# A change to a kernel

A Trainium2 kernel in Tile. Each change is traced through the code before it is run; then its result is given, and at the end why.

## The inputs

From the reference program:

~~~python
D_MODEL = 1024
BATCH = 1
SEQ = 256
DEPTH = 2
A_HEADS = 8
A_HEAD_DIM = 64
IDX_HEADS = 8
IDX_DIM = 64
TOPK_MAX = 256
B_HEADS = 8
Q_RANK = 256
KV_RANK = 128
NOPE_DIM = 64
ROPE_DIM = 32
V_DIM = 64
ROPE_THETA = 10000.0
NUM_BUCKETS = 32
MAX_DISTANCE = 128
D_FF = 2816
CONV_WIDTH = 3
Q_BLOCK = 128
LN_EPS = 1e-5
RMS_EPS = 1e-6
DEEPNORM_ALPHA = (2 * DEPTH) ** 0.25
DEEPNORM_BETA = (8 * DEPTH) ** -0.25
A_WIDTH = A_HEADS * A_HEAD_DIM
B_WIDTH = B_HEADS * V_DIM
SPLIT_SIZES = (A_WIDTH, A_WIDTH, A_WIDTH, IDX_HEADS * IDX_DIM, IDX_DIM, IDX_HEADS,
               Q_RANK, KV_RANK, ROPE_DIM, D_MODEL, D_MODEL)
IN_WIDTH = sum(SPLIT_SIZES)
kernel_name = "hybrid_dsa_mla_convffn_deepnorm"
~~~

The reference program's inputs, by name, type and shape:

~~~text
x: float32 [1, 256, 1024]
c: float32 [1, 1024]
positions: int32 [1, 256]
rel_bias: float32 [32, 8]
w_ada: float32 [2, 1024, 6144]
b_ada: float32 [2, 6144]
w_in: float32 [2, 1024, 4584]
q_norm_g: float32 [2, 256]
w_uq: float32 [2, 256, 768]
kv_norm_g: float32 [2, 128]
w_ukv: float32 [2, 128, 1024]
w_branch_a: float32 [2, 512, 1024]
w_branch_b: float32 [2, 512, 1024]
w_out: float32 [2, 1024, 1024]
ln1_g: float32 [2, 1024]
ln1_b: float32 [2, 1024]
w_up: float32 [2, 1024, 5632]
conv_w: float32 [2, 3, 5632]
conv_b: float32 [2, 5632]
w_down: float32 [2, 2816, 1024]
ln2_g: float32 [2, 1024]
ln2_b: float32 [2, 1024]
~~~

## The kernel

This version passes the check below. Parts that the changes do not touch are left out, as marked.

~~~python
import math
from contextlib import ExitStack, nullcontext
import numpy as np
import concourse.bass as bass
import concourse.tile as tile
from concourse import mybir
F32 = mybir.dt.float32
F32R = mybir.dt.float32r
BF = mybir.dt.bfloat16
I32 = mybir.dt.int32
AF = mybir.ActivationFunctionType
OP = mybir.AluOpType
AX = mybir.AxisListType
P = 128
D = 1024
T = 256
L = 2
KD = D // P
HEADS = 8
FF = 2816
NFF = FF // P
TOPK = T // 4
ALPHA = float((2 * L) ** 0.25)
LN_EPS = 1e-5
RMS_EPS = 1e-6
NEG = -3.0e38
TAKEN = -3.4e38
BIG = 1.0e30
G1 = 12
NATIVE = 3
ADA0 = ((0,), (1,), (2,), (3,), (4,), (5,), (6,), (7,))
SIGNS = 8
AHEAD, RAW, NHI, NLO = 3, 4, 4, 4
WV = (1, 1, 2, 1, 1, 1, 1, 1)
ORD = 0
GATES = (3, 2)
OUTV = (3, 7)
KRT = 1
X0 = 2
LAG0, LAG1, LAG2 = 5, 4, 1
CUTS = {("ada", 0, 8): (1024,), ("g1", 0, 0): (512,)}
G2 = 8
UPAIRS = NFF - G2 // 2
V_BADA, V_QG, V_KVG, V_L1G, V_L1B, V_L2G, V_L2B, V_CW, V_CB = 0, 48, 50, 51, 59, 67, 75, 83, 215
VL = 259
V_R, V_RP = L * VL, L * VL + 8
NVEC = L * VL + 16
C_ID, C_TRI, C_LO, C_FRQ, C_PH, C_SG = 0, 128, 256, 257, 258, 260
NCST = 261
QA, KA, VA, IQ, IK, IW, CQ, CKV, KR, GA, GB = 0, 512, 1024, 1536, 2048, 2112, 2120, 2376, 2504, 2536, 3560
def _units():
    out = []
    def gap(w, which):
        if which in GAPS:
            w.append((("adap",) + GAPS[which], "adap", 2048))
    for l in range(L):
# ... lines 57 to 62 left out
        for i in range(2):
            w.append((("qa", l, i), "w", 2048))
        w.append((("uq", l), "w", 2048))
        w.append((("ukv", l), "w", 1024))
# ... lines 67 to 89 left out
        ada = _ada_after(l)
        for key, kind, width in w:
            out.append((key, kind, width))
            for a in ada.pop(key, ()):
                out.append((("ada",) + a, "ada", 2048))
        assert not ada, ada
    return out
GAPS = {("ln1", 0): (1, 8), ("ln2", 0): (1, 40), ("ln1", 1): (1, 44)}
def _ada_after(l):
    out = {}
    for (layer, n), key in zip(_ada_list(), ADA_AT):
        if key[1] == l:
            out.setdefault(key, []).append((layer, n, n + 1))
    return out
def _ada_list():
    r = [(0, n) for n in range(16, 48, 2)] + [(1, n) for n in range(0, 48, 2)]
    return [x for x in r if x not in GAPS.values()]
ADA_AT = [
    ("va", 0, 1), ("gb", 0, 1), ("gb", 0, 2), ("gb", 0, 2), ("gb", 0, 2), ("gb", 0, 3), ("gb", 0, 3), ("gb", 0, 3),
    ("wb", 0, 0), ("wb", 0, 0), ("wb", 0, 0), ("wb", 0, 0), ("wa", 0, 0), ("wo", 0, 0), ("wo", 0, 3), ("upp", 0, 8),
    ("dn", 0, 0, 2), ("dn", 0, 1, 0), ("dn", 0, 1, 1), ("dn", 0, 1, 1), ("dn", 0, 1, 2), ("dn", 0, 2, 0),
    ("dn", 0, 3, 0), ("g1", 1, 0), ("g1", 1, 3), ("g1", 1, 5), ("g1", 1, 7), ("ga", 1, 2), ("gb", 1, 1), ("gb", 1, 2),
    ("gb", 1, 2), ("wb", 1, 1), ("wa", 1, 0), ("wa", 1, 1), ("wo", 1, 0), ("upp", 1, 15), ("dn", 1, 2, 1),
]
def _build(nc, tc, ctx, stream, xt, cbc, ctr, posl, vecs, cst, outp, dbg=None):
    cp = ctx.enter_context(tc.tile_pool(name="cp", bufs=1))
    wp = ctx.enter_context(tc.tile_pool(name="wp", bufs=1))
    ap_ = ctx.enter_context(tc.tile_pool(name="ap", bufs=1))
    pp = ctx.enter_context(tc.tile_pool(name="pp", bufs=1, space=bass.MemoryType.PSUM))
    V, S, PE = nc.vector, nc.scalar, nc.tensor
    def big(tag, name, dt=F32, shape=(P, 4, T)):
        return ap_.tile(list(shape), dt, name=name, tag=tag)
    def bank(tag, name):
        return pp.tile([P, 512], F32, name=name, tag=tag, bufs={"mm": 3, "at": 4, "st": 1}[tag])
    pos_i = wp.tile([P, 64 + T], I32, name="pos_i", tag="cv", bufs=4)
    vec = cp.tile([P, NVEC], F32, name="vec")
    cs = cp.tile([P, NCST], F32, name="cs")
    cb = cp.tile([P, D], F32, name="cb")
    XA = cp.tile([P, KD, T], F32, name="XA")
    XB = cp.tile([P, KD, T], F32, name="XB")
    crow = XA[0:1, 0:4].rearrange("p a b -> p (a b)")
    onerow = cp.tile([1, P], F32, name="onerow")
    ct = cp.tile([P, KD], F32, name="ct")
    nc.sync.dma_start(crow, cbc)
    V.memset(onerow, 1.0)
    def vcol(l, off, n=1):
        return vec[:, l * VL + off:l * VL + off + n]
    units = _units()
    offs, items, first = [], [], {}
    o = 0
    for u, (key, kind, width) in enumerate(units):
        offs.append(o)
        o += P * width
        first[key] = len(items)
        for c in range(0, width, 1024):
            items.append((u, c, min(1024, width - c)))
    uidx = {u[0]: i for i, u in enumerate(units)}
    hf0 = {}
    raws, split = {}, {}
    state = {"dma": 0, "item": 0, "lo": None}
    mod = [cp.tile([P, 48], F32, name=f"mod{l}") for l in range(L)]
    def after(x):
        return tc.issue_after(x.ins) if x is not None else nullcontext()
    def load(upto):
        while state["dma"] <= min(upto, len(units) - 1):
            u = state["dma"]
            if units[u][0][:2] == ("g1", 0):
                k = units[u][0][2]
                k0, k1 = (0, 1) if k == 0 else (k, k + 2) if k % 2 else (0, 0)
                if k1:
                    k1 = min(k1, KD)
                    nc.sync.dma_start(XB[:, k0:k1], xt[:, k0:k1])
            if units[u][0] == ("qa", 0, 0):
                nc.sync.dma_start(ct, ctr)
                S.activation(ct, ct, AF.Silu)
# ... lines 165 to 170 left out
            t = wp.tile([P, 2048], F32, name=f"raw{u}", tag="raw", bufs=RAW)
            w = units[u][2]
            src = stream[offs[u]:offs[u] + P * w].rearrange("(p w) -> p w", w=w)
            cuts = CUTS.get(units[u][0][:3], ())
            for c, e in zip((0,) + cuts, cuts + (w,)):
                nc.sync.dma_start(t[:, c:e], src[:, c:e])
            if u == 0:
                nc.sync.dma_start(vec[:, :V_QG], vecs[:, :V_QG])
            raws[u] = t
            state["dma"] += 1
    def emit_item(i):
        u, c, n = items[i]
        key, kind, width = units[u]
        load(u)
        raw = raws[u]
        if kind == "adap":
            pass
        elif kind == "ada":
            l, j = key[1], key[2 + c // 1024]
            with after(state["lo"]):
                V.scalar_tensor_tensor(out=raw[:, c:c + D], in0=raw[:, c:c + D], scalar=1.0, in1=cb, op0=OP.mult, op1=OP.mult,
                                       accum_out=mod[l][:, j:j + 1])
            j0 = key[2]
            if key[3] != j0 + 1:
# ... lines 195 to 197 left out
        else:
            hi = wp.tile([P, 1024], F32R, name=f"hi{i}", tag="whi", bufs=NHI)
            lo = wp.tile([P, 1024], F32R, name=f"lo{i}", tag="wlo", bufs=NLO)
            if key[0] == "g1" and key[1] == 0 and c:
                n -= NATIVE * P
            cuts = tuple(x - c for x in CUTS.get(key, ()) if c < x < c + n)
            for a, e in zip((0,) + cuts, cuts + (n,)):
                S.activation(hi[:, a:e], raw[:, c + a:c + e], AF.Copy)
                x = V.tensor_sub(lo[:, a:e], raw[:, c + a:c + e], hi[:, a:e].bitcast(F32))
# ... lines 207 to 210 left out
    def gap_fill(which, after):
# ... lines 212 to 217 left out
        with tc.issue_after(after.ins):
            for k in range(KD):
                PE.matmul(b[:, :T], ct[:, k:k + 1].to_broadcast([P, P]), raw[:, k * T:(k + 1) * T],
                          start=(k == 0), stop=(k == KD - 1))
        sc = wp.tile([P, P], F32, name=f"adapx{l}{j}", tag="mt", bufs=1)
        for n in range(2):
            V.scalar_tensor_tensor(out=sc, in0=b[:, n * P:(n + 1) * P], scalar=1.0, in1=ident, op0=OP.mult, op1=OP.mult,
                                   accum_out=mod[l][:, j + n:j + n + 1])
        V.tensor_add(mod[l][:, j:j + 2], mod[l][:, j:j + 2], vcol(l, V_BADA + j, 2))
    def advance(i):
        while state["item"] <= min(i, len(items) - 1):
            emit_item(state["item"])
            state["item"] += 1
    def ahead(i, n):
        while n > 0 and i + 1 < len(items):
            i += 1
            if units[items[i][0]][1] == "w":
                n -= 1
        return i
    def get(key, part=0):
        i = first[key] + part
        advance(ahead(i, AHEAD))
        return split[i]
    def mm3(out, whl, xhl, wcol, xsl, start, stop, passes=(0, 1, 2)):
        for p in passes:
            PE.matmul(out, whl[p // 2][:, wcol], xhl[p % 2][xsl], start=start and p == 0, stop=stop and p == 2,
                      skip_group_check=True)
    load(0)
    for h in range(2):
        b = bank("at", f"cb{h}")
        PE.matmul(b, onerow, crow[:, h * 512:(h + 1) * 512], start=True, stop=True)
        S.activation(cb[:, h * 512:(h + 1) * 512], b, AF.Silu)
    load(RAW - 1)
    V.tensor_scalar_add(vcol(0, V_BADA + 8, 8), vcol(0, V_BADA + 8, 8), 1.0)
    V.tensor_scalar_add(vcol(0, V_BADA + 32, 8), vcol(0, V_BADA + 32, 8), 1.0)
    ident = cs[:, C_ID:C_ID + P]
    ones1k = cp.tile([P, P], F32, name="ones1k")
    ones256 = cp.tile([P, P], F32, name="ones256")
    identb = cp.tile([P, P], BF, name="identb")
    future = cp.tile([P, 384], F32, name="future")
    trib = cp.tile([P, P], BF, name="trib")
    rope = cp.tile([P, T], F32, name="rope")
    biast = cp.tile([P, HEADS, 384], F32, name="biast")
    def consts():
        for o in (8, 32):
            V.tensor_scalar_add(vcol(1, V_BADA + o, 8), vcol(1, V_BADA + o, 8), 1.0)
        V.memset(ones1k, 1.0 / 1024)
        V.memset(ones256, 1.0 / 256)
        V.tensor_copy(identb, ident)
        tri = cs[:, C_TRI:C_TRI + P]
        V.memset(future[:, P:2 * P], 0.0)
        for c in (0, 2 * P):
            V.tensor_scalar(future[:, c:c + P], tri, -1.0, NEG, OP.add, OP.mult)
        V.tensor_scalar(trib, tri, -1.0, BIG, OP.add, OP.mult)
    posf = wp.tile([P, 64 + T], F32, name="posf", tag="pr", bufs=5)
    def rope_table():
        ang = wp.tile([P, T], F32, name="ang", tag="pr", bufs=5)
        kk = wp.tile([P, T], F32, name="kk", tag="rsA", bufs=1)
        V.tensor_scalar_mul(ang, posf[:, 64:], cs[:, C_FRQ:C_FRQ + 1])
        V.tensor_scalar(kk, ang, 1.0 / (2 * math.pi), cs[:, C_PH + 1:C_PH + 2], OP.mult, OP.add)
        V.tensor_scalar_add(kk, kk, 12582912.0)
        V.tensor_scalar_add(kk, kk, -12582912.0)
        c1 = 6.28125
        c2 = float(np.float32(np.round((2 * math.pi - c1) * 2 ** 20) / 2 ** 20))
        c3 = float(np.float32(2 * math.pi - c1 - c2))
        for c in (c1, c2, c3):
            V.scalar_tensor_tensor(ang, kk, -c, ang, OP.mult, OP.add)
        V.tensor_scalar_add(ang, ang, cs[:, C_PH:C_PH + 1])
        V.tensor_scalar(ang, ang, 3.141592, -3.141592, OP.min, OP.max)
        S.activation(rope, ang, AF.Sin)
    dparts = [cp.tile([P, 32], BF, name=f"dp{j}") for j in range(3)]
    thr = cp.tile([P, 64], F32, name="thr")
    def bias_prep():
        V.tensor_copy(posf, pos_i)
        V.tensor_scalar(thr, posf[:, :64], cs[:, C_LO:C_LO + 1], -1.0, OP.add, OP.mult)
        V.tensor_scalar_add(thr, thr, 0.5)
        rest = cp.tile([P, HEADS], F32, name="drest")
        part = cp.tile([P, HEADS], BF, name="dpart")
        V.tensor_scalar_mul(rest, vec[:, V_R:V_R + 8], 0.5)
        V.scalar_tensor_tensor(rest, vec[:, V_RP:V_RP + 8], cs[:, C_SG:C_SG + 1], rest, OP.mult, OP.add)
        for j in range(3):
            V.memset(dparts[j], 0.0)
# ... lines 300 to 304 left out
    steps = [ap_.tile([P, 8, T], BF, name=f"step{j}", tag=t) for j, t in enumerate(("q0", "q1", "k0", "k1"))]
    steps += [ap_.tile([P, 16, P], BF, name=f"step{j + 4}", tag=t) for j, t in enumerate(("va", "vb"))]
    blocks = [0]
    def bias_rest():
        for g in range(KD * SIGNS, 64):
            bias_signs(g)
            if g % 4 == 3:
                yield
        while blocks[0] < 6:
            bias_block(blocks[0])
            blocks[0] += 1
            yield
    def bias_signs(g):
        st = steps[g // 8][:, g % 8] if g < 32 else steps[4 + (g - 32) // 16][:, g % 16]
        S.activation(st, posf[:, 64 + (0 if g < 32 else P):], AF.Sign, bias=thr[:, g:g + 1])
    def bias_block(n):
        sb, half, q = ((0, 0, 0), (0, 0, 1), (0, 1, 0), (0, 1, 1), (1, 0, 1), (1, 1, 1))[n]
        b = bank("st", f"bb{n}")
        for gl in range(16):
            g = sb * 32 + half * 16 + gl
            st = steps[g // 8][:, g % 8, q * P:(q + 1) * P] if g < 32 else steps[4 + (g - 32) // 16][:, g % 16]
            for j in range(3):
                PE.matmul(b[:, gl * 32:gl * 32 + 32], st, dparts[j], start=(gl == 0 and j == 0), stop=(j == 2),
                          skip_group_check=True)
        o = (0 if q == 0 else P) + sb * P + half * 64
        S.activation(biast[:, :, o:o + 64].rearrange("p h s -> p s h"), b.rearrange("p (s h) -> p s h", h=HEADS), AF.Copy)
    tmp_n = [0]
    def tmp(tag, shape=(P, T), dt=F32, bufs=2):
        tmp_n[0] += 1
        return wp.tile(list(shape), dt, name=f"{tag}_{tmp_n[0]}", tag=tag, bufs=bufs)
    def rsqrt(v, w):
        y = tmp("cv" if w > T else "rsA", (P, w), bufs=4 if w > T else 1)
        a = tmp("cv" if w > T else "sq", (P, w), bufs=4 if w > T else 2)
        S.activation(y, v, AF.Abs_reciprocal_sqrt)
        S.activation(a, y, AF.Square)
        V.scalar_tensor_tensor(v, a, -0.5, v, OP.mult, OP.mult)
        last = V.scalar_tensor_tensor(y, v, 1.5, y, OP.add, OP.mult)
        return y, last
    def weave(main, side, a=1, b=1):
        m = s = True
        while m or s:
            for _ in range(a):
                if m:
                    m = next(main, "end") != "end"
            for _ in range(b):
                if s:
                    s = next(side, "end") != "end"
    def run(gen):
        for _ in gen:
            pass
    hh = [None, None]
    def new_h(name):
        hh[0] = ap_.tile([P, KD, T], F32R, name=f"hh{name}", tag="hh")
        hh[1] = ap_.tile([P, KD, T], F32R, name=f"hl{name}", tag="hl")
    def kinner(key, parts, kper, nt, xhl, evict, tag="mm", name=""):
        banks = [bank(tag, f"{name}b{j}") for j in range(nt // 2)]
        for part in range(parts):
            whl = get(key, part)
            for kk in range(kper):
                k = part * kper + kk
                for n in range(nt):
                    mm3(banks[n // 2][:, (n % 2) * T:(n % 2 + 1) * T], whl, xhl,
                        slice((kk * nt + n) * P, (kk * nt + n + 1) * P), (slice(None), k),
                        start=(k == 0 and n % 2 == 0), stop=(k == parts * kper - 1))
                if kk % 2 == 1 or nt > 2:
                    yield
        for j, b in enumerate(banks):
            evict(j, b)
    def layer(l, hchunk, xres):
        new = lambda s: f"{s}{l}"
# ... lines 375 to 378 left out
        for k in range(KD):
# ... lines 380 to 383 left out
            for n, passes in [(n, (0, 2)) for n in range(G1)] + [(n, (1,)) for n in range(G1)] if k == 0 else \
                    [(n, (0, 1, 2)) for n in range(G1)]:
                whl = whl0 if n < 8 else whl1
                if l == 0 and n >= G1 - NATIVE:
                    if 0 not in passes:
                        continue
                    PE.matmul(banks[n // 2][:, (n % 2) * T:(n % 2 + 1) * T], raws[uidx[("g1", l, k)]][:, n * P:(n + 1) * P],
                              hf0[k], start=(k == 0 and n % 2 == 0), stop=(k == KD - 1), skip_group_check=True)
                    continue
                mm3(banks[n // 2][:, (n % 2) * T:(n % 2 + 1) * T], whl, hx, slice((n % 8) * P, (n % 8 + 1) * P),
                    (slice(None), k), start=(k == 0 and n % 2 == 0), stop=(k == KD - 1), passes=passes)
            if l == 0:
                if k == 0:
                    bias_prep()
                for g in range(k * SIGNS, min(64, (k + 1) * SIGNS)):
                    bias_signs(g)
                if blocks[0] < 6 and (16, 16, 32, 32, 48, 64)[blocks[0]] <= min(64, (k + 1) * SIGNS) - 2:
                    bias_block(blocks[0])
                    blocks[0] += 1
        iq = big("iq", new("iq"))
        misc = big("misc", new("misc"))
        ka = big("ka", new("ka"))
        ik2 = ap_.tile([P, T], F32, name=new("ik2"), tag="ik2")
        for j, (t, o) in enumerate(((iq, 0), (iq, 2), (misc, 0), (misc, 2), (ka, 0), (ka, 2))):
            S.activation(t[:, o:o + 2].rearrange("p a b -> p (a b)"), banks[j], AF.Copy)
        S.activation(ik2[64:128], banks[2][0:64, :T], AF.Copy)
        kx = misc[:, 0]
        qa = big("qa", new("qa"))
        va = ap_.tile([P, 2, 512], F32, name=new("va"), tag="va")
        iw8 = ap_.tile([P, 2, HEADS], F32, name=new("iw8"), tag="iw8")
        scr = ap_.tile([P, 384], F32, name=new("scr"), tag="scr")
        selm = ap_.tile([P, 384], BF, name=new("selm"), tag="selm")
        nhl = (big("g0", new("nh"), F32R), big("g1", new("nl"), F32R))
        rstd = [None]
        def main_qa():
            for i in range(2):
                def ev(j, b, i=i):
                    S.activation(qa[:, 2 * i:2 * i + 2].rearrange("p a b -> p (a b)"), b, AF.Copy, scale=0.125)
                yield from kinner(("qa", l, i), 2, 4, 2, hx, ev, name=new(f"qa{i}"))
        def side_scores():
            sq = big("g2", new("sq"))
            S.activation(sq[:, 0:3], misc[:, 1:4], AF.Square)
            b = bank("st", new("rms"))
            V.tensor_add(sq[:, 1], sq[:, 1], sq[:, 2])
            PE.matmul(b[:, :T], ones256, sq[:, 1], start=True, stop=True, skip_group_check=True)
            PE.matmul(b[:, T:], ones256, sq[:, 0], start=False, stop=True, skip_group_check=True)
            krot = tmp("pr", bufs=5)
            nc.sync.dma_start(krot[96:112], misc[80:96, 0])
            nc.sync.dma_start(krot[112:128], misc[64:80, 0])
            bt = bank("at", new("iwt"))
            for q in range(2):
                PE.transpose(bt[:, q * P:(q + 1) * P], kx[:, q * P:(q + 1) * P], ident)
            for q in range(2):
                V.tensor_scalar_mul(iw8[:, q], bt[:, q * P + 96:q * P + 96 + HEADS], float(IDXS))
            v = tmp("cv", (P, 512), bufs=4)
            V.tensor_scalar(v[:, :T], b[:, :T], 1.0, RMS_EPS, OP.mult, OP.add)
            V.tensor_scalar(v[:, T:], b[:, T:], 2.0, RMS_EPS, OP.mult, OP.add)
            rstd[0], _ = rsqrt(v, 512)
            yield
            nf = big("g3", new("nf"))
            for j in range(3):
                src = misc[:, 2 + j] if j < 2 else misc[:, 1]
                g = vcol(l, V_QG + j)
                V.scalar_tensor_tensor(nf[:, j], src, g, rstd[0][:, 0:T] if j < 2 else rstd[0][:, T:], OP.mult, OP.mult)
            S.activation(nhl[0][:, 0:3], nf[:, 0:3], AF.Copy)
            V.tensor_sub(nhl[1][:, 0:3], nf[:, 0:3], nhl[0][:, 0:3].bitcast(F32))
            t1 = tmp("rl", (P, 384))
            V.tensor_mul(t1[64:96, :T], krot[96:128], rope[96:128])
            krt = tmp("rl", (P, 384))
            V.tensor_mul(krt[64:96, :T], kx[64:96], rope[64:96])
            V.tensor_add(krt[64:96, :T], krt[64:96, :T], t1[64:96, :T])
            for half in range(2):
                for r in (64, 96):
                    src = krt[64:96, :T].unsqueeze(1).to_broadcast([32, 4, T])
                    if KRT:
                        nc.sync.dma_start(kT[half][r:r + 32], src)
                    else:
                        S.activation(kT[half][r:r + 32], src, AF.Copy)
            yield
            for t in range(HEADS // 2):
                bs = [bank("at", new(f"sc{2 * t + e}")) for e in range(2)]
                for c, keys, start in ((slice(0, P), slice(0, P), True), (slice(P, 384), slice(0, T), False)):
                    qs = slice(0, P) if start else slice(P, T)
                    for e in range(2):
                        o = 64 * e
                        PE.matmul(bs[e][:, c], iq[o:o + 64, t, qs], (kx, ik2)[e][o:o + 64, keys], start=start, stop=True,
                                  skip_group_check=True)
                for e in range(2):
                    h = 2 * t + e
                    rl = tmp("rl", (P, 384))
                    S.activation(rl, bs[e][:, :384], AF.Relu, scale=0.125)
                    prev, op = (scr, OP.add) if h else (future, OP.subtract)
                    V.scalar_tensor_tensor(scr[:, 0:P], rl[:, 0:P], iw8[:, 0, h:h + 1], prev[:, 0:P], OP.mult, op)
                    V.scalar_tensor_tensor(scr[:, P:], rl[:, P:], iw8[:, 1, h:h + 1], prev[:, P:], OP.mult, op)
                    if e == 0:
                        yield
                yield
        kT = [ap_.tile([P, 4, T], F32, name=new(f"kT{i}"), tag=f"k{i}") for i in range(2)]
        qT = [ap_.tile([P, 4, T], F32, name=new(f"qT{i}"), tag=f"q{i}") for i in range(2)]
        vb = ap_.tile([P, 2, 512], F32, name=new("vb"), tag="vb")
        def main_low():
            w0 = get(("uq", l), 0)
            w1 = get(("uq", l), 1)
            for j in range(4):
                b = bank("mm", new(f"uq{j}"))
                for hj in range(2):
                    h = 2 * j + hj
                    for k, whl in ((0, w0), (1, w1)):
                        mm3(b[:, hj * T:(hj + 1) * T], whl, nhl, slice(h * P, (h + 1) * P), (slice(None), k),
                            start=(hj == 0 and k == 0), stop=(k == 1))
                q = qT[j // 2][:, (2 * j) % 4:(2 * j) % 4 + 2]
# ... lines 495 to 499 left out
            for j in range(2):
                b = bank("mm", new(f"uk{j}"))
                for n in range(2):
                    mm3(b[:, n * T:(n + 1) * T], wk, nhl, slice((2 * j + n) * P, (2 * j + n + 1) * P), (slice(None), 2),
                        start=(n == 0), stop=True)
                bv = b.rearrange("p (a b) -> p a b", a=2)
                kv = kT[j].rearrange("p (a two) b -> p a two b", two=2)
# ... lines 507 to 509 left out
            for q in range(2):
                b = bank("mm", new(f"uv{q}"))
                sl = slice(q * P, (q + 1) * P)
                for n, (a, c) in enumerate(((0, 0), (0, 1), (1, 0))):
                    PE.matmul(b, nhl[a][:, 2, sl], wk[c][:, 512:1024], start=(n == 0), stop=(n == 2), skip_group_check=True)
                S.activation(vb[:, q], b, AF.Copy)
                yield
        def main_va():
            for i in range(2):
                b = bank("mm", new(f"va{i}"))
                for part in range(2):
                    whl = get(("va", l, i), part)
                    for kk in range(4):
                        k = part * 4 + kk
                        for q in range(2):
                            sl = slice(q * P, (q + 1) * P)
                            for n, (a, c) in enumerate(((0, 0), (0, 1), (1, 0))):
                                PE.matmul(b[:, q * T:(q + 1) * T], hx[a][:, k, sl], whl[c][:, kk * T:(kk + 1) * T],
                                          start=(k == 0 and q == 0 and n == 0), stop=(k == KD - 1 and n == 2),
                                          skip_group_check=True)
                        if kk % 2 == 1:
                            yield
                S.activation(va[:, :, i * T:(i + 1) * T], b.rearrange("p (q c) -> p q c", q=2), AF.Copy)
        gt = [None] * 4
        def main_gate(which, i0, i1):
            for i in range(i0, i1):
                slot = (0 if which == "ga" else 2) + i // 2
                if gt[slot] is None:
                    gt[slot] = big(f"g{slot}", new(f"gate{slot}"))
                def ev(j, b, i=i, slot=slot):
                    o = 2 * (i % 2)
                    S.activation(gt[slot][:, o:o + 2].rearrange("p a b -> p (a b)"), b, AF.Tanh, scale=0.5)
                yield from kinner((which, l, i), 2, 4, 2, hx, ev, name=new(f"{which}{i}"))
        def side_topk():
            for r in range(TOPK // 8):
                for sl in (slice(0, P), slice(P, 384)):
                    m8 = tmp("m8", (P, 8), bufs=4)
                    V.max(out=m8, in_=scr[:, sl])
                    V.match_replace(out=scr[:, sl], in_to_replace=m8, in_values=scr[:, sl], imm_value=TAKEN)
                yield
            V.scalar_tensor_tensor(scr, scr, -3.2e38, future, OP.is_le, OP.is_gt)
            V.tensor_scalar(selm, scr, -1.0, BIG, OP.add, OP.mult)
            yield
        def attention(kind, y):
            prob, pt = {}, {}
            vals = vb if kind == "b" else va
            ssum = tmp("ssum", (P, HEADS, 2), bufs=2)
            rsum = tmp("rsum", (P, HEADS, 2), bufs=2)
            cuts = (slice(0, P), slice(P, 384))
            yb = [None]
            def logits(t):
                bs = [bank("at", new(f"{kind}l{2 * t + e}")) for e in range(2)]
                if kind == "b":
                    for e in range(2):
                        q, k = qT[t // 2][:, (2 * t + e) % 4], kT[t // 2][:, (2 * t + e) % 4]
                        for c in (slice(0, P), slice(2 * P, 3 * P)):
                            PE.matmul(bs[e][:, c], identb, trib, start=(c.start == 0), stop=False, skip_group_check=True)
                        PE.matmul(bs[e][:, 0:P], q[:, 0:P], k[:, 0:P], start=False, stop=True, skip_group_check=True)
                        PE.matmul(bs[e][:, P:384], q[:, P:T], k, start=False, stop=True, skip_group_check=True)
                else:
                    for e in range(2):
                        PE.matmul(bs[e][:, 0:384], identb, selm, start=True, stop=False, skip_group_check=True)
                    for c, qs, keys in ((cuts[0], cuts[0], cuts[0]), (cuts[1], slice(P, T), slice(0, T))):
                        for e in range(2):
                            o = 64 * e
                            PE.matmul(bs[e][:, c], qa[o:o + 64, t, qs], ka[o:o + 64, t, keys], start=False, stop=True,
                                      skip_group_check=True)
                for e in range(2):
                    h, b = 2 * t + e, bs[e]
                    p = tmp("pr", (P, 384), bufs=5)
                    mx = tmp("mx", (P, 2), bufs=4)
                    nm = tmp("nm", (P, 2), bufs=4)
                    if kind == "b":
                        for j, sl in enumerate(cuts):
                            V.tensor_reduce(out=mx[:, j:j + 1], in_=b[:, sl], axis=AX.X, op=OP.max)
                        sc, src = float((64 + 32) ** -0.5), b
                    else:
                        for j, sl in enumerate(cuts):
                            V.tensor_tensor_reduce(out=p[:, sl], in0=b[:, sl], in1=biast[:, h, sl], scale=1.0, scalar=NEG,
                                                   op0=OP.add, op1=OP.max, accum_out=mx[:, j:j + 1])
                        sc, src = 1.0, p
                    V.tensor_scalar_mul(nm, mx, -sc)
                    for j, sl in enumerate(cuts):
                        S.activation(p[:, sl], src[:, sl], AF.Exp, bias=nm[:, j:j + 1], scale=sc,
                                     accum_out=ssum[:, h, j:j + 1])
                    prob[h] = p
            def turn(t):
                for h in (2 * t, 2 * t + 1):
                    b = bank("at", new(f"{kind}t{h}"))
                    p = prob.pop(h)
                    for j in range(3):
                        PE.transpose(b[:, j * P:(j + 1) * P], p[:, j * P:(j + 1) * P], ident)
                    pt[h] = tmp("cv", (P, 384), bufs=4)
                    S.activation(pt[h], b[:, :384], AF.Copy)
            def values(t):
                for h in (2 * t, 2 * t + 1):
                    hc = slice(h * 64, h * 64 + 64)
                    if h % 4 == 0:
                        yb[0] = bank("st", new(f"{kind}y{h}"))
                    p = pt.pop(h)
                    y0 = yb[0][:, (h % 4) * 64:(h % 4) * 64 + 64]
                    y1 = yb[0][:, T + (h % 4) * 64:T + (h % 4) * 64 + 64]
                    PE.matmul(y0, p[:, 0:P], vals[:, 0, hc], start=(h % 4 == 0), stop=True, skip_group_check=True)
                    PE.matmul(y1, p[:, P:2 * P], vals[:, 0, hc], start=False, stop=False, skip_group_check=True)
                    PE.matmul(y1, p[:, 2 * P:3 * P], vals[:, 1, hc], start=False, stop=True, skip_group_check=True)
                    if h % 4 == 3:
                        hs = slice(h - 3, h + 1)
                        V.reciprocal(rsum[:, hs], ssum[:, hs])
                        for q in range(2):
                            V.tensor_mul(
                                y[:, q, (h - 3) * 64:(h + 1) * 64].rearrange("p (a d) -> p a d", a=4),
                                yb[0][:, q * T:(q + 1) * T].rearrange("p (a d) -> p a d", a=4),
                                rsum[:, hs, q].unsqueeze(2).to_broadcast([P, 4, 64]))
            n = HEADS // 2
            for step in range(n + 2):
                if step < n:
# ... lines 626 to 631 left out
                yield
        def to_features(ytok, yhl, kind):
            for j in range(2):
                b = bank("at", new(f"{kind}f{j}"))
                for n in range(2):
                    for q in range(2):
                        f = 2 * j + n
                        PE.transpose(b[:, n * T + q * P:n * T + (q + 1) * P], ytok[:, q, f * P:(f + 1) * P], ident)
                hi = yhl[0][:, 2 * j:2 * j + 2].rearrange("p a b -> p (a b)")
                lo = yhl[1][:, 2 * j:2 * j + 2].rearrange("p a b -> p (a b)")
                S.activation(hi, b, AF.Copy)
                V.tensor_sub(lo, b, hi.bitcast(F32))
                yield
        def chain(*gens):
            for g in gens:
                yield from g
        weave(main_qa(), chain(side_scores(), bias_rest() if l == 0 else iter(())), WV[0], WV[1])
        ytb = ap_.tile([P, 2, 512], F32, name=new("ytb"), tag="iq")
# ... lines 650 to 652 left out
        yta = ap_.tile([P, 2, 512], F32, name=new("yta"), tag="vb")
        weave(main_gate("gb", GATES[1], 4), chain(to_features(ytb, ybhl, "b"), attention("a", yta)), WV[6], WV[7])
        yahl = (big("k0", new("yah"), F32R), big("k1", new("yal"), F32R))
        def ev_b(i):
            def ev(j, b):
                g = gt[2 + i][:, 2 * j:2 * j + 2].rearrange("p a b -> p (a b)")
                V.scalar_tensor_tensor(g, g, 1.0, b, OP.add, OP.mult)
            return ev
        new_h(new("g"))
        mx_ = (hh[0], hh[1])
        def ev_a(i):
            def ev(j, b):
                g = gt[i][:, 2 * j:2 * j + 2].rearrange("p a b -> p (a b)")
                g2 = gt[2 + i][:, 2 * j:2 * j + 2].rearrange("p a b -> p (a b)")
                V.scalar_tensor_tensor(g, g, 1.0, b, OP.add, OP.mult)
                V.tensor_add(g, g, g2)
                n = 4 * i + 2 * j
                hi = mx_[0][:, n:n + 2].rearrange("p a b -> p (a b)")
                lo = mx_[1][:, n:n + 2].rearrange("p a b -> p (a b)")
                S.activation(hi, g, AF.Copy)
                V.tensor_sub(lo, g, hi.bitcast(F32))
            return ev
        def main_branch(which, i, xhl, ev):
            yield from kinner((which, l, i), 2, 2, 4, xhl, ev, tag="at" if i else "mm", name=new(f"{which}{i}"))
# ... lines 677 to 682 left out
        gh = ap_.tile([P, 8], F32, name=new("gh"), tag="gh")
        V.tensor_scalar_mul(gh, mod[l][:, 16:24], 0.5)
        lnst = ln_begin(new("ln1"), gh, 0)
        for i in range(4):
            if i < 3:
                run(kinner(("wo", l, i), 2, 4, 2, mx_, lambda j, b, i=i: lnst["y"](i, b), name=new(f"wo{i}")))
            else:
                w0, w1 = get(("wo", l, i), 0), get(("wo", l, i), 1)
                for j in range(2):
                    b = bank("mm", new(f"wo3{j}"))
                    for k in range(KD):
                        mm3(b[:, :T], (w0, w1)[k // 4], mx_, slice((k % 4 * 2 + j) * P, (k % 4 * 2 + j + 1) * P),
                            (slice(None), k), start=(k == 0), stop=(k == KD - 1))
                    lnst["y"](3, b, (j,), T * j)
            if i < 3:
# ... lines 698 to 703 left out
        def h2t(i):
            c = i // 4
            if c not in h2:
                n = min(4, NFF - 4 * c)
                a, b_ = [("iq", "misc"), ("ka", "qa"), ("va", "vb"), ("q0", "q1"), ("k0", "k1"), ("g0", "g1")][c]
                h2[c] = (big(a, new(f"h2h{c}"), F32R), big(b_, new(f"h2l{c}"), F32R))
            return [t[:, i % 4] for t in h2[c]]
        def ev_up(i, b):
            t = tmp("cv", (P, 512), bufs=4)
            for half in range(2):
                c = i + NFF * half
                S.activation(t[:, half * T:(half + 1) * T], b[:, half * T:(half + 1) * T], AF.Identity,
                             scale=vcol(l, V_CW + 88 + c), bias=vcol(l, V_CB + c))
            for half in range(2):
                c = i + NFF * half
                o = half * T
                V.scalar_tensor_tensor(t[:, o + 1:o + T], b[:, o:o + T - 1], vcol(l, V_CW + 44 + c), t[:, o + 1:o + T], OP.mult, OP.add)
                V.scalar_tensor_tensor(t[:, o + 2:o + T], b[:, o:o + T - 2], vcol(l, V_CW + c), t[:, o + 2:o + T], OP.mult, OP.add)
            S.activation(t[:, :T], t[:, :T], AF.Silu)
            f = tmp("sq", (P, T), bufs=2)
            V.tensor_mul(f, t[:, :T], t[:, T:])
            hi, lo = h2t(i)
# ... lines 726 to 729 left out
        for k in range(KD):
# ... lines 731 to 733 left out
            for n, passes in [(n, (0, 2)) for n in range(G2)] + [(n, (1,)) for n in range(G2)] if k == 0 else \
                    [(n, (0, 1, 2)) for n in range(G2)]:
                mm3(banks[n // 2][:, (n % 2) * T:(n % 2 + 1) * T], whl, hx2, slice(n * P, (n + 1) * P),
                    (slice(None), k), start=(k == 0 and n % 2 == 0), stop=(k == KD - 1), passes=passes)
        queue = list(enumerate(banks))
        for i in range(UPAIRS):
            if i >= X0:
                lnst["x"](i - X0)
            run(kinner(("upp", l, i), 2, 4, 2, hx2, lambda j, b, i=i: queue.append((G2 // 2 + i, b)),
                       tag="at" if i % 7 < 3 or i % 7 == 6 else "mm", name=new(f"upp{i}")))
            while len(queue) > max(LAG0 - i // LAG1, LAG2):
                ev_up(*queue.pop(0))
        for q in queue:
            ev_up(*q)
        lnst = ln_begin(new("ln2"), mod[l][:, 40:48], 1)
        for n in range(3):
            b = bank("mm", new(f"dn{n}"))
            for c in range(3):
                for part in range(2):
                    whl = get(("dn", l, n, c), part)
                    for kk in range(4 if (c < 2 or part == 0) else 2):
                        k = c * 8 + part * 4 + kk
                        xh = h2[k // 4]
                        for j in range(2):
                            mm3(b[:, j * T:(j + 1) * T], whl, xh, slice((kk * 2 + j) * P, (kk * 2 + j + 1) * P),
                                (slice(None), k % 4), start=(k == 0 and j == 0), stop=(k == NFF - 1))
            lnst["y"](n, b)
            lnst["after"](n)
        for j in range(2):
            b = bank("mm", new(f"dn3{j}"))
            for k in range(NFF):
                whl = get(("dn", l, 3, 2 * j + k // 16), k % 16 // 8)
                mm3(b[:, :T], whl, h2[k // 4], slice(k % 8 * P, (k % 8 + 1) * P), (slice(None), k % 4),
                    start=(k == 0), stop=(k == NFF - 1))
            lnst["y"](3, b, (j,), T * j)
# ... lines 769 to 775 left out
    def ln_begin(name, gcol, which):
# ... lines 777 to 780 left out
        def bc(t, n):
            return t.unsqueeze(1).to_broadcast([P, n, T])
        def y(i, b, js=(0, 1), o=0):
            for j in js:
                n = 2 * i + j
                V.scalar_tensor_tensor(XB[:, n], b[:, j * T - o:(j + 1) * T - o], gcol[:, n:n + 1], XA[:, n], OP.mult, OP.add)
                if n == KD - 2:
                    S.activation(sqs[:, 2], XB[:, n], AF.Square)
# ... lines 789 to 791 left out
                if n == KD - 1:
# ... lines 793 to 795 left out
                    parts = [(acc[:, 0], acc[:, 2])] + ([] if which else [(XB[:, n - 1], sqs[:, 2])]) + [(XB[:, n], sqs[:, 3])]
                    for m, pair in enumerate(parts):
                        for bank_, src in zip(sums[1:], pair):
                            st["pe"] = PE.matmul(bank_[:, :T], ones1k, src, start=(m == 0), stop=(m == len(parts) - 1),
                                                 skip_group_check=True)
        def after(i):
            if i == 0:
                sums[0] = bank("at", f"{name}m")
                PE.matmul(sums[0][:, :T], ones1k, XB[:, 0], start=True, stop=True, skip_group_check=True)
                mt = tmp("mt", bufs=1)
                S.activation(mt, sums[0][:, :T], AF.Copy, scale=float(KD))
                V.tensor_sub(XA[:, 4:8], XA[:, 4:8], bc(mt, 4))
                st["mt"] = mt
# ... lines 809 to 813 left out
            if i == 2:
                S.activation(sqs[:, 0:2], XB[:, 4:6], AF.Square)
                V.tensor_add(acc[:, 0:2], acc[:, 0:2], XB[:, 4:6])
                V.tensor_add(acc[:, 2:4], acc[:, 2:4], sqs[:, 0:2])
                warm = tmp("warm", (P, 1), bufs=1)
                S.activation(warm, XB[:, 4, 0:1], AF.Abs_reciprocal_sqrt)
                f = acc.rearrange("p (a two) b -> p a two b", two=2)
# ... lines 821 to 823 left out
    def ln_end(st, l, go, bo, sc, sh):
# ... lines 825 to 827 left out
        A = B = None
        if sc is not None:
            A = ap_.tile([P, 8], F32, name=f"{name}A", tag="lnA")
            B = ap_.tile([P, 8], F32, name=f"{name}B", tag="lnB")
# ... lines 832 to 834 left out
        ag = ap_.tile([P, 8], F32, name=f"{name}ag", tag="lnag")
        ab = ap_.tile([P, 8], F32, name=f"{name}ab", tag="lnab")
# ... lines 837 to 852 left out
        def norm(k):
            if k:
                with tc.issue_after(last.ins):
                    V.tensor_sub(XB[:, k], XB[:, k], b[:, :T])
                    V.tensor_mul(XB[:, k], XB[:, k], y)
        def hchunk(k):
            norm(k)
            hf = tmp("rl", bufs=2)
            for dst in (hh[0][:, k], hf):
                if (dst is hf and k == 1) or (dst is not hf and k == 0):
                    V.tensor_scalar(dst, XB[:, k], A[:, k:k + 1], B[:, k:k + 1], OP.mult, OP.add)
                else:
                    st["hh"] = S.activation(dst, XB[:, k], AF.Identity, scale=A[:, k:k + 1], bias=B[:, k:k + 1])
            V.tensor_sub(hh[1][:, k], hf, hh[0][:, k].bitcast(F32))
        def xnew(k):
            if k < KD:
                with tc.issue_after(st["hh"].ins):
                    S.activation(XA[:, k], XB[:, k], AF.Identity, scale=ag[:, k:k + 1], bias=ab[:, k:k + 1])
# ... lines 871 to 900 left out
    def h0(k):
        hf = hf0[k] = tmp("rl", bufs=2)
        sc, sh = mod[0][:, 8 + k:9 + k], mod[0][:, k:k + 1]
        advance(first[("ada", 0, 8 + k, k)] + 1)
        V.tensor_scalar(hf, XB[:, k], sc, sh, OP.mult, OP.add)
        S.activation(hh[0][:, k], XB[:, k], AF.Identity, scale=sc, bias=sh)
        V.tensor_sub(hh[1][:, k], hf, hh[0][:, k].bitcast(F32))
        if k == KD - 1:
            consts()
            rope_table()
    def xa0(k):
        S.activation(XA[:, k], XB[:, k], AF.Copy, scale=ALPHA)
# ... lines 913 to 916 left out
IDXS = HEADS ** -0.5
def _pack(w, k0, k1, cols):
    sub = w[k0 * P:k1 * P].reshape(k1 - k0, P, -1)[:, :, cols]
    return np.ascontiguousarray(sub.transpose(1, 0, 2)).reshape(P, -1)
# ... lines 921 to 930 left out
    for key, kind, width in _units():
# ... lines 932 to 967 left out
def _host_vecs(i):
    col = lambda v: v.reshape(-1, P).T
    out = []
    for l in range(L):
        out += [col(i["b_ada"][l]), col(i["q_norm_g"][l]), col(i["kv_norm_g"][l]), col(i["ln1_g"][l]), col(i["ln1_b"][l]),
                col(i["ln2_g"][l]), col(i["ln2_b"][l])] + [col(i["conv_w"][l][j]) for j in range(3)] + [col(i["conv_b"][l])]
    rb = i["rel_bias"]
    out += [np.tile(rb, (4, 1)), np.tile(np.roll(rb, 1, axis=0), (4, 1))]
    return np.ascontiguousarray(np.concatenate(out, axis=1))
def _host_consts():
# ... lines 978 to 982 left out
    c[:, C_LO] = np.tile(np.array(lo, np.float32), 4)
# ... lines 984 to 992 left out
def _arrays(inputs):
    i = {k: np.asarray(v) for k, v in inputs.items()}
    pos = i["positions"][0]
    posl = np.concatenate([np.repeat(pos.reshape(64, 4).T, 32, axis=0), np.tile(pos, (P, 1))], axis=1)
# ... lines 997 to 1005 left out
def kernel(**inputs):
    import concourse.bacc as bacc
    from concourse.bass_utils import run_bass_kernel_spmd
    nc = bacc.Bacc("TRN2", target_bir_lowering=False, num_devices=1)
    arrays = _arrays(inputs)
    args = [nc.dram_tensor(n, a.shape, mybir.dt.from_np(a.dtype), kind="ExternalInput").ap() for n, a in arrays.items()]
    out = nc.dram_tensor("out", (P, KD, T), F32, kind="ExternalOutput").ap()
    with tile.TileContext(nc) as tc, ExitStack() as ctx:
        _build(nc, tc, ctx, *args, out)
    r = run_bass_kernel_spmd(nc, [arrays], core_ids=[0])
    o = r.results[0]["out"]
    return np.ascontiguousarray(o.transpose(2, 1, 0).reshape(1, T, D))
~~~

## The check

Each version is built for the chip and then run in the instruction-level simulator with its race detector on. The run must end, and the outputs must be finite and agree with the reference within bounds. A version can fail by a data race, a semaphore race, a deadlock, NaN or inf, wrong values, a read of memory that it has not written, or a refusal by the build. The simulator fills memory that was never written with NaN and refuses most reads of bytes that still belong to an earlier tile. Tile gives a tile its slot at its first write; tiles of one tag take their slots in the order in which the code first writes them, while other ready work may be reordered; a deadlock over slots is found when the kernel is built.

## Change 1, to the kernel above

~~~diff
--- before.py
+++ after.py
@@ -128,7 +128,7 @@
     XA = cp.tile([P, KD, T], F32, name="XA")
     XB = cp.tile([P, KD, T], F32, name="XB")
     crow = XA[0:1, 0:4].rearrange("p a b -> p (a b)")
-    onerow = cp.tile([1, P], F32, name="onerow")
+    onerow = wp.tile([1, P], F32, name="onerow", tag="cv", bufs=4)
     ct = cp.tile([P, KD], F32, name="ct")
     nc.sync.dma_start(crow, cbc)
     V.memset(onerow, 1.0)
@@ -253,9 +253,7 @@
     ident = cs[:, C_ID:C_ID + P]
     ones1k = cp.tile([P, P], F32, name="ones1k")
     ones256 = cp.tile([P, P], F32, name="ones256")
-    identb = cp.tile([P, P], BF, name="identb")
     future = cp.tile([P, 384], F32, name="future")
-    trib = cp.tile([P, P], BF, name="trib")
     rope = cp.tile([P, T], F32, name="rope")
     biast = cp.tile([P, HEADS, 384], F32, name="biast")
     def consts():
@@ -263,12 +261,10 @@
             V.tensor_scalar_add(vcol(1, V_BADA + o, 8), vcol(1, V_BADA + o, 8), 1.0)
         V.memset(ones1k, 1.0 / 1024)
         V.memset(ones256, 1.0 / 256)
-        V.tensor_copy(identb, ident)
         tri = cs[:, C_TRI:C_TRI + P]
         V.memset(future[:, P:2 * P], 0.0)
         for c in (0, 2 * P):
             V.tensor_scalar(future[:, c:c + P], tri, -1.0, NEG, OP.add, OP.mult)
-        V.tensor_scalar(trib, tri, -1.0, BIG, OP.add, OP.mult)
     posf = wp.tile([P, 64 + T], F32, name="posf", tag="pr", bufs=5)
     def rope_table():
         ang = wp.tile([P, T], F32, name="ang", tag="pr", bufs=5)
@@ -412,7 +408,6 @@
         va = ap_.tile([P, 2, 512], F32, name=new("va"), tag="va")
         iw8 = ap_.tile([P, 2, HEADS], F32, name=new("iw8"), tag="iw8")
         scr = ap_.tile([P, 384], F32, name=new("scr"), tag="scr")
-        selm = ap_.tile([P, 384], BF, name=new("selm"), tag="selm")
         nhl = (big("g0", new("nh"), F32R), big("g1", new("nl"), F32R))
         rstd = [None]
         def main_qa():
@@ -548,7 +543,7 @@
                     V.match_replace(out=scr[:, sl], in_to_replace=m8, in_values=scr[:, sl], imm_value=TAKEN)
                 yield
             V.scalar_tensor_tensor(scr, scr, -3.2e38, future, OP.is_le, OP.is_gt)
-            V.tensor_scalar(selm, scr, -1.0, BIG, OP.add, OP.mult)
+            V.tensor_scalar(scr, scr, -1.0, BIG, OP.add, OP.mult)
             yield
         def attention(kind, y):
             prob, pt = {}, {}
@@ -557,40 +552,41 @@
             rsum = tmp("rsum", (P, HEADS, 2), bufs=2)
             cuts = (slice(0, P), slice(P, 384))
             yb = [None]
+            bm = {}
+            def masked_bias(t):
+                for h in (2 * t, 2 * t + 1):
+                    bm[h] = tmp("bm", (P, 384), bufs=4)
+                    nc.gpsimd.tensor_add(bm[h], biast[:, h], scr)
             def logits(t):
                 bs = [bank("at", new(f"{kind}l{2 * t + e}")) for e in range(2)]
                 if kind == "b":
                     for e in range(2):
                         q, k = qT[t // 2][:, (2 * t + e) % 4], kT[t // 2][:, (2 * t + e) % 4]
-                        for c in (slice(0, P), slice(2 * P, 3 * P)):
-                            PE.matmul(bs[e][:, c], identb, trib, start=(c.start == 0), stop=False, skip_group_check=True)
-                        PE.matmul(bs[e][:, 0:P], q[:, 0:P], k[:, 0:P], start=False, stop=True, skip_group_check=True)
+                        PE.matmul(bs[e][:, 0:P], q[:, 0:P], k[:, 0:P], start=True, stop=True, skip_group_check=True)
                         PE.matmul(bs[e][:, P:384], q[:, P:T], k, start=False, stop=True, skip_group_check=True)
                 else:
-                    for e in range(2):
-                        PE.matmul(bs[e][:, 0:384], identb, selm, start=True, stop=False, skip_group_check=True)
+                    if t == 0:
+                        masked_bias(0)
+                    if t + 1 < HEADS // 2:
+                        masked_bias(t + 1)
                     for c, qs, keys in ((cuts[0], cuts[0], cuts[0]), (cuts[1], slice(P, T), slice(0, T))):
                         for e in range(2):
                             o = 64 * e
-                            PE.matmul(bs[e][:, c], qa[o:o + 64, t, qs], ka[o:o + 64, t, keys], start=False, stop=True,
-                                      skip_group_check=True)
+                            PE.matmul(bs[e][:, c], qa[o:o + 64, t, qs], ka[o:o + 64, t, keys], start=(c.start == 0),
+                                      stop=True, skip_group_check=True)
                 for e in range(2):
                     h, b = 2 * t + e, bs[e]
                     p = tmp("pr", (P, 384), bufs=5)
                     mx = tmp("mx", (P, 2), bufs=4)
                     nm = tmp("nm", (P, 2), bufs=4)
-                    if kind == "b":
-                        for j, sl in enumerate(cuts):
-                            V.tensor_reduce(out=mx[:, j:j + 1], in_=b[:, sl], axis=AX.X, op=OP.max)
-                        sc, src = float((64 + 32) ** -0.5), b
-                    else:
-                        for j, sl in enumerate(cuts):
-                            V.tensor_tensor_reduce(out=p[:, sl], in0=b[:, sl], in1=biast[:, h, sl], scale=1.0, scalar=NEG,
-                                                   op0=OP.add, op1=OP.max, accum_out=mx[:, j:j + 1])
-                        sc, src = 1.0, p
+                    add, op = (future, OP.subtract) if kind == "b" else (bm.pop(h), OP.add)
+                    sc = float((64 + 32) ** -0.5) if kind == "b" else 1.0
+                    for j, sl in enumerate(cuts):
+                        V.tensor_tensor_reduce(out=p[:, sl], in0=b[:, sl], in1=add[:, sl], scale=1.0, scalar=NEG,
+                                               op0=op, op1=OP.max, accum_out=mx[:, j:j + 1])
                     V.tensor_scalar_mul(nm, mx, -sc)
                     for j, sl in enumerate(cuts):
-                        S.activation(p[:, sl], src[:, sl], AF.Exp, bias=nm[:, j:j + 1], scale=sc,
+                        S.activation(p[:, sl], p[:, sl], AF.Exp, bias=nm[:, j:j + 1], scale=sc,
                                      accum_out=ssum[:, h, j:j + 1])
                     prob[h] = p
             def turn(t):
~~~

### Trace

1. Hunks in order.
   - `onerow` moves from pool `cp` to `wp`, tag "cv" (bufs=4), still `[1, P]`.
   - `identb` and `trib` lose their tiles, and the `tensor_copy` and `tensor_scalar` that wrote them go.
   - `selm` (`[P, 384]` BF) goes.
   - The end of `side_topk` writes its mask into `scr` in place.
   - `attention` gets `masked_bias`: tag "bm", bufs=4, `nc.gpsimd.tensor_add(bm[h], biast[:, h], scr)`.
   - The mask matmuls go for both kinds, and the `start` flags move to the q·k matmuls in the "at" banks.
   - Both kinds now add a mask with `tensor_tensor_reduce` into `p` (tag "pr") and take Exp in place.

2. `onerow` in "cv". The memset `V.memset(onerow, 1.0)` is the first write, and the two `cb{h}` matmuls are the last printed reads. The tag is sized by the `(P, 512)` F32 tiles, 2048 bytes, so 512 bytes fit. Could the slot starve or be taken too soon? The other early user is `pos_i`, whose load falls in left-out lines. Together they take two of four slots, in whichever order. `pos_i` ends at `V.tensor_copy(posf, pos_i)` in `bias_prep`. A later "cv" tile taking onerow's slot depends on the two `cb` matmuls, which depend only on `crow` and the memset. No cycle arises.

3. Removed names. In the printed lines `identb`, `trib` and `selm` were read only in `logits`, and every such read is gone. The left-out lines cannot be checked for others.

4. Space per partition, in bytes, rounding small tiles to 32.
   - Before the change, cp: 2144 + 1056 + 4096 + 16384 + 512 + 32 + 384 + 1024 + 256 + 1536 + 256 + 1024 + 12288 + 192 + 256 + 64 = 41504.
   - wp: cv 8192, raw 32768, whi and wlo 32768, mt 1024, pr 7680, rsA 1024, sq 2048, rl 3072, five small tags 640, warm 32 = 89248.
   - ap: hh and hl 16384, iq/misc/ka/qa 16384, ik2 1024, va and vb 8192, iw8 64, scr 1536, selm 768, g0 to g3 16384, q0/q1/k0/k1 16384, small 160 = 77280.
   - The sum is 208032. The Trainium skill's SBUF page gives about 208 KiB usable.
   - The change adds 4 × 1536 = 6144 and frees 512 + 256 + 256 + 768 = 1792, net 4352, giving 212384. That leaves about 450 bytes.
   - `acc` and `sqs` in `ln_begin` are left out. At 4096 bytes each they could not have fitted even before under tags of their own, so they share counted tags. Some small left-out tile could still matter. The printed sum fits, narrowly.

5. In-place mask. `V.scalar_tensor_tensor(scr, scr, -3.2e38, future, OP.is_le, OP.is_gt)` gives 1 where a taken entry meets `future` 0, and 0 elsewhere (against 3e38, `1 > 3e38` is false). Then `V.tensor_scalar(scr, scr, -1.0, BIG, OP.add, OP.mult)` gives 0 or -1e30. Does the overlap break under a two-port mode? Source and destination coincide exactly, so each port overwrites only elements it has itself read. The hazard on the VectorE page is for shifted overlap. The values equal the old `selm` up to bf16 rounding of 1e30.

6. `masked_bias` operands. All three are SBUF F32 `[P, 384]`, so GpSimd touches no PSUM. Who wrote `biast`? `bias_block` offsets for n = 0..5 are 0, 128, 64, 192, 256, 320, each 64 wide, covering 0 to 384. `bias_rest` in the first weave of layer 0 drains the blocks that remain. Who wrote `scr`? Both cuts at every head in `side_scores`, then topk. The position of `side_topk` is left out, but `selm` had to be finished before attention "a" in the same place.

7. Slots of "bm". At t=0, `masked_bias(0)` and `masked_bias(1)` fill slots for h=0..3, then the reduces pop h=0 and 1. At t=1 `masked_bias(2)` writes h=4 and 5, needing the slots of h=0 and 1, whose readers were emitted at t=0. At t=2 h=6 and 7 take the slots of h=2 and 3, read at t=1. At t=3 the guard `t + 1 < HEADS // 2` is false. Layer 1 starts over with all readers emitted. Every wanted slot has its last reader earlier in the code, so nothing circles. The layer 1 `scr` tile must follow the GpSimd reads of layer 0; those are ordinary tile accesses, tracked.

8. PSUM flags, kind "b". `bs[e][:, 0:P]` has `start=True` over 128 output partitions, which clears the bits of the whole bank; the second matmul, `P:384` with `start=False`, finds its bits clear and overwrites. No column of 0 to 384 is left unwritten or added to stale data. The PSUM page's rule for one `first_mm` per bank fits.

9. Kind "a". The order is e=0 cut 0 (start), e=1 cut 0 (start), e=0 cut 1, e=1 cut 1. `c.start == 0` holds for `slice(0, P)` only. Row tiles 0 and 64 now run with no full-height matmul in front. Could two row tiles hit one bank? `bs[0]` receives only partitions 0 to 63 and `bs[1]` only 64 to 127, and two live tiles have different banks. Earlier occupants of an "at" bank have finished, since their evacuating readers must end before the slot is given. The collision does not occur.

10. Arithmetic, kind "b". `future` is `(tri - 1) * NEG`: 0 where allowed, +3e38 where not, and 0 in `P:2P`. `b - future` rounds to -3e38, with no overflow, as the logits are far below an ulp there. The triangles sit at columns 0:P and 2P:3P, where `trib` was added before. The diagonal keeps the row maximum finite. Exp sees about 0.102 × (-3e38) = -3.1e37 plus a modest bias, finite, giving 0. `consts()` writes all three pieces of `future` at k = 7 of `h0`, before any attention.

11. Arithmetic, kind "a". `b + (biast + scr)`: selected entries add an exact 0 to the bias, so the result is as before; others go to about -1e30 and Exp gives 0. `bm.pop(h)` is evaluated only for kind "a", once per h, and the key was put there at the same or the previous t.

12. Reduce and Exp operands. One PSUM input (`b`) and one SBUF input, all starting at partition 0, so neither the two-PSUM-input trap nor the quadrant hang applies. In kind "b", `p` is now first written by VectorE; both cuts cover 0:384 before Exp reads them. "pr" has five slots and takes two per step, the same pattern kind "a" had; the step loop in `attention` is partly left out. VectorE waits there on PE transposes of earlier heads, whose inputs come from earlier Exps. No wait runs backwards on the printed lines.

13. Weighing. No certain fault was found. The narrowest place is space, about 450 bytes by the printed tiles. The riskiest new access is GpSimd's `tensor_add` into a recycled "bm" slot, closed by the reads popped one step earlier in the `tensor_tensor_reduce` loop. The forecast is that the version passes, with a refusal for lack of space as the main residual risk.

Verdict before the run: it passes the check (chance of passing: 85 in 100).

### Result

The version passed the check. It also gave the right result on a Trainium2 chip.

## Why change 1 passed

A near version produced NaN or inf:

~~~text
NonfiniteError: dt.float32@pr_41_1685_set:[[384, 128], [1, 128]]_acted has 8128 nonfinite elements, 49.609375%
~~~

From that version to this one:

~~~diff
--- before.py
+++ after.py
@@ -580,9 +580,9 @@
                     mx = tmp("mx", (P, 2), bufs=4)
                     nm = tmp("nm", (P, 2), bufs=4)
-                    add = future if kind == "b" else bm.pop(h)
+                    add, op = (future, OP.subtract) if kind == "b" else (bm.pop(h), OP.add)
                     sc = float((64 + 32) ** -0.5) if kind == "b" else 1.0
                     for j, sl in enumerate(cuts):
                         V.tensor_tensor_reduce(out=p[:, sl], in0=b[:, sl], in1=add[:, sl], scale=1.0, scalar=NEG,
-                                               op0=OP.add, op1=OP.max, accum_out=mx[:, j:j + 1])
+                                               op0=op, op1=OP.max, accum_out=mx[:, j:j + 1])
                     V.tensor_scalar_mul(nm, mx, -sc)
                     for j, sl in enumerate(cuts):
~~~

The place easiest to break is the sign with which kind "b" applies `future`. The code decides it: `V.tensor_scalar(future[:, c:c + P], tri, -1.0, NEG, OP.add, OP.mult)` gives 0 where `tri` is 1 and +3e38 where it is 0. The mask must therefore be subtracted, as `add, op = (future, OP.subtract) if kind == "b" else (bm.pop(h), OP.add)` does. Masked logits become about -3e38, the row maximum stays a real logit, and Exp gives 0. For kind "a", `bm` carries the bias plus 0 or about -1e30, so `OP.add` is right.

The near version added `future`. Its message names a "pr" tile, a 128 by 128 view with row step 384, and 8128 nonfinite elements of 16384. 128 × 127 / 2 is 8128, exactly the strict triangle that the causal mask forbids in the first cut. There `b + future` is about +3e38 and becomes the row maximum. The sums stay finite; likely the Exp of `sc` times that value plus `nm` fails, because two terms near 3.1e37 cancel to a rounding residue far above what Exp can hold. The message does not give the value inside the activation. The passing run has the same shapes, with only the operator changed.

The trace in hindsight. The partitions that step 9 names are those of the SBUF operands: each output covers all 128 partitions of its bank. Step 10 decided it: it derived "0 where allowed, +3e38 where not" and followed `b - future` to a finite argument whose Exp is 0. Step 11 did the same for the added `bm`. The near version's count fits that derivation. Step 4's sums recount to 208032 and 212384; the pass settles its doubt about space in the unseen `acc` and `sqs`. Step 3 on hidden readers of the removed names, step 6 on the placing of `side_topk`, and steps 2 and 12 on left-out lines rested on code not printed; the pass settles that these did not fail there. Step 13's risk ranking put space and slot reuse first and did not name the mask's sign, the slip the near version shows.

To carry over. When a mask tile made for one use is reused as an operand of another, work out its stored sign from the line that writes it, and follow a masked and an allowed entry through the chosen operator, the row maximum and Exp.
